# A change to a kernel

A Trainium2 kernel in raw Bass. Each change is traced through the code before it is run; then its result is given, and at the end why.

## The inputs

From the reference program:

~~~python
D_MODEL = 2048
BATCH = 1
SEQ = 256
DEPTH = 2
CHUNK = 64
N_A_LAYERS = DEPTH // 2
N_B_LAYERS = DEPTH - N_A_LAYERS
MEM_LEN = 256
MEM_HEADS = 4
MEM_WIDTH = D_MODEL // 4
MEM_HEAD_DIM = MEM_WIDTH // MEM_HEADS
MAIN_WIDTH = D_MODEL - MEM_WIDTH
SSM_HEAD_DIM = 64
SSM_HEADS = MAIN_WIDTH // SSM_HEAD_DIM
SSM_GROUPS = 4
SSM_STATE = 128
CONV_WIDTH = 4
SSM_CONV_DIM = MAIN_WIDTH + 2 * SSM_GROUPS * SSM_STATE
IN_A_WIDTH = MAIN_WIDTH + SSM_CONV_DIM + SSM_HEADS + MEM_WIDTH
DT_MIN = 1e-3
DT_MAX = 1e-1
ATTN_HEAD_DIM = 64
ATTN_HEADS = MAIN_WIDTH // ATTN_HEAD_DIM
KV_HEADS = 4
WINDOW = 128
WINDOW_CHUNKS = WINDOW // CHUNK
ROPE_THETA = 10000.0
IN_B_WIDTH = MAIN_WIDTH + MEM_WIDTH
KV_WIDTH = 2 * KV_HEADS * ATTN_HEAD_DIM
PEER_HEADS = 8
PEER_KEYS = 128
PEER_EXPERTS = PEER_KEYS * PEER_KEYS
PEER_QUERY_DIM = 128
PEER_TOPK = 16
PEER_BLOCK = 128
DEEPNORM_ALPHA = (2.0 * DEPTH) ** 0.25
DEEPNORM_BETA = (8.0 * DEPTH) ** -0.25
LN_EPS = 1e-5
RMS_EPS = 1e-5
~~~

The reference program's inputs, by name, type and shape:

~~~text
x: float32 [1, 256, 2048]
mem: float32 [1, 256, 2048]
positions: int32 [1, 256]
w_in_a: float32 [1, 2048, 4632]
conv_w: float32 [1, 4, 2560]
conv_b: float32 [1, 2560]
dt_bias: float32 [1, 24]
a_log: float32 [1, 24]
d_skip: float32 [1, 24]
ssm_norm_g: float32 [1, 1536]
w_kv_shared: float32 [2048, 512]
w_in_b: float32 [1, 2048, 2048]
attn_sinks: float32 [1, 24]
w_mem_kv: float32 [2, 2048, 1024]
w_out: float32 [2, 2048, 2048]
ln_g: float32 [2, 2, 2048]
ln_b: float32 [2, 2, 2048]
peer_wq: float32 [2, 2048, 1024]
peer_subkeys: float32 [2, 8, 2, 128, 64]
peer_u: float32 [2, 16384, 2048]
peer_v: float32 [2, 16384, 2048]
~~~

## The kernel

This version passes the check below. Parts that the changes do not touch are left out, as marked.

~~~python
import itertools
import concourse.bass as bass
from concourse import mybir
F32 = mybir.dt.float32
F32R = mybir.dt.float32r
U32 = mybir.dt.uint32
I32 = mybir.dt.int32
BF16 = mybir.dt.bfloat16
ALU = mybir.AluOpType
ACT = mybir.ActivationFunctionType
AX = mybir.AxisListType
P = 128
TOK = 256
NT = TOK // P
D = 2048
KC = D // P
PC = D // 2
RING = 4
QX = 4
CQ = KC // QX
# ... lines 21 to 31 left out
PEER_H = 8
KEYS = 128
TOPK = 16
UNITS = NT * PEER_H
# ... lines 36 to 41 left out
S_MEM, S_INA, S_OUT, S_WQ, S_EXP, S_INB = 16, 36, KC, PEER_H, KEYS, 20
# ... lines 43 to 57 left out
T_U0 = T_WQ0 + S_WQ
T_INB = T_U0 + S_EXP
T_WQ1 = T_INB + S_INB
T_U1 = T_WQ1 + S_WQ
# ... lines 62 to 73 left out
NS = 64
ND = TOK - NS
PAIRS = PEER_H * TOPK // 2
SLOTS = 3
BODY = 4
TRIPS_E = S_EXP // BODY
HEAD_TRIPS = 16
REP_TRIP = 7
WIDE = 8
SPREAD0, SPREAD_END = HEAD_TRIPS * BODY // WIDE, S_EXP // WIDE
QUADS = ND // 4
Q_TRIP = QUADS // (SPREAD_END - SPREAD0)
# ... lines 86 to 91 stand in the diff
assert sum(map(sum, UNIT_LOWS)) == 2 * (HEAD_TRIPS - 1) * BODY
assert sum(map(sum, UNIT_DOTS)) + len(DOT_PIECE) * (SPREAD_END - SPREAD0) == PAIRS
ACC_FROM, ACC_TO = 2, 119
class Chain:
    def __init__(self, eng, sem, settled=None):
        self.settled = settled
        self.eng, self.sem, self.n, self.loop = eng, sem, 0, None
# ... lines 99 to 124 left out
def build(nc, dram):
    ctxs = []
    def sem(name):
        c = nc.semaphore(name)
        ctxs.append(c)
        return c.__enter__()
# ... lines 131 to 142 left out
    xh, xl = xx[:, :, 0, :], xx[:, :, 1, :]
# ... lines 144 to 146 left out
    hring = sb("hring", [P, BODY, ND], F32)
    act_at = at[0]
    act_t = sb("act_t", [P, 2, ND], F32)
    act = sb("act", [P, 2, 2 * TOK], F32R)
    act_l, act_h = act[:, :, 0:TOK], act[:, :, TOK:2 * TOK]
    ffn_dup, ffn_l, ffn_h = act[:, :, 0:NS], act[:, :, NS:NS + ND], act[:, :, NS + ND:NS + 2 * ND]
# ... lines 153 to 160 left out
    hid = sb("hid", [P, PAIRS], F32)
    ident_r = sb("ident_r", [P, P], F32R)[:, :]
# ... lines 163 to 165 left out
    def A(off, *shape, dt=F32):
        n = 1
        for k in shape:
            n *= k
        assert off + n <= S_EXP * TOK
        v = arena[:, off:off + n]
        if dt is not F32:
            v = v.bitcast(dt)
        names = "abcd"[:len(shape)]
        if len(shape) == 1:
            return v
        return v.rearrange(f"p ({' '.join(names)}) -> p {' '.join(names)}",
                           **{c: k for c, k in zip(names[1:], shape[1:])})
    psc = nc.psum_tensor("ps", [P, 8, 512], F32)
    ctxs.append(psc)
    ps = psc.__enter__()
# ... lines 182 to 199 left out
    dtw_f = nc.alloc_sbuf_tensor_at("dtw_r", [P, (KC + 2) * 2 * SSM_HEADS], F32R, offset=arena_at + 4 * 31488)
# ... lines 201 to 208 left out
    vn1 = A(22672, NT, TOK)
# ... lines 210 to 213 left out
    ang = A(25872, 6, TOK)
    kvt_all = A(0, S_MEM, TOK)
    vn_spill = A(4096, 2, 512)
    xn = A(0, NT, D)
# ... lines 218 to 241 stand in the diff
    gate_s = sel_t[:, 0, 0:PAIRS]
    raw_full = [sem(f"raw_full{j}") for j in range(RING)]
    hi_ready, lo_ready, piece_used = sem("hi_ready"), sem("lo_ready"), sem("piece_used")
    evac_done, cross_out, fold_done = sem("evac_done"), sem("cross_out"), sem("fold_done")
# ... lines 246 to 252 left out
        sem(n) for n in ("dt_ready", "dtx_ready", "dte_ready", "dtl_in", "dtl_ready"))
# ... lines 254 to 265 left out
    acth_ready, actl_ready, act_ready = sem("acth_ready"), sem("actl_ready"), sem("act_ready")
    ident_ready = sem("ident_ready")
    var_ready, std_ready, rstd_ready = sem("var_ready"), sem("std_ready"), sem("rstd_ready")
    xn0_ready, xn1_ready = sem("xn0_ready"), sem("xn1_ready")
    xtr_ready, xta_ready = sem("xtr_ready"), sem("xta_ready")
    xtd_ready = sem("xtd_ready")
# ... lines 272 to 278 stand in the diff
    rot_ready, rope_done, kdup_ready, kdup_evac = (sem(n) for n in ("rot_ready", "rope_done", "kdup_ready", "kdup_evac"))
    vtr1_ready, vn1_ready = sem("vtr1_ready"), sem("vn1_ready")
    out_done = sem("out_done")
    xr_ready, xr_evac = sem("xr_ready"), sem("xr_evac")
# ... lines 283 to 285 left out
    gs_ready, hid_ready, hidg_ready = sem("gs_ready"), sem("hid_ready"), sem("hidg_ready")
    low_moved, up_moved = sem("low_moved"), sem("up_moved")
    dup_ready, xz_ready = sem("dup_ready"), sem("xz_ready")
# ... lines 289 to 291 left out
    h_dram, spill = dram["h"], dram["spill"]
# ... lines 293 to 297 left out
    def _(sp):
        def piece(src, row, p, j, first=False):
            if not first:
                sp.wait_ge(lo_ready, p - (RING - 1))
            sp.dma_start(raw[:, j, :], src[row, :, :]).then_inc(raw_full[j], 16)
# ... lines 303 to 312 left out
        for dst, name in ((ident_in, "ident"), (iota, "iota"), (par[:, 0:C_COLS], "cols")):
            sp.dma_start(dst, dram[name]).then_inc(consts_in, 16)
        sp.dma_start(par[:, C_COLS:R_EPS], dram["rows"].partition_broadcast(P)).then_inc(consts_in, 16)
        sp.dma_start(lcon[:, 0:2, :], dram["tri"]).then_inc(l0_in, 16)
        sp.dma_start(dtw[:, :, :], dram["dtw"]).then_inc(l0_in, 16)
        stream(w_in, RING, RING, 2 * S_MEM - RING)
        for q in range(QX):
            sp.wait_ge(x_ready, q + 1)
            load_x("xT", q)
        sp.wait_ge(vn_ready, 4)
        sp.dma_start(spill[:, 0:1024], kvt_all[:, 8:12, :]).then_inc(spill_done, 16)
        sp.dma_start(spill[:, 1024:2048], vn_spill[:, :, :]).then_inc(spill_done, 16)
        stream(w_in, P_INA, P_INA, 2 * (S_INA + S_OUT + S_WQ))
        def experts(layer, u0, v0):
            row0 = layer * 2 * S_EXP
            sp.wait_ge(x_ready, QX * (3 if layer == 0 else 5))
            sp.dma_start(subk[:, :, :], dram["subk"][layer, :, :, :]).then_inc(subk_in, 16)
            sp.dma_start(rep, dram["rep"]).then_inc(subk_in, 16)
            def v_piece(k, n, j):
                sp.wait_ge(lo_ready, k * 2 + (v0 + n - (RING - 1)))
                sp.dma_start(raw[:, j, :], v_in[k + (layer * S_EXP + n // 2), :, n % 2, :]).then_inc(raw_full[j], 16)
# ... lines 334 to 366 stand in the diff
        sp.wait_ge(x_ready, QX * 4)
        sp.dma_start(rcon[:, :, :], dram["rcon"]).then_inc(l1_in, 16)
        sp.dma_start(posi, dram["pos"].partition_broadcast(P)).then_inc(l1_in, 16)
        sp.wait_ge(spill_done, 32)
        sp.dma_start(kvt[:, 0:4, :], spill[:, 0:1024]).then_inc(l1_in, 16)
        sp.dma_start(vn[:, :, :], spill[:, 1024:2048]).then_inc(l1_in, 16)
        stream(w_in, P_INB - 4 * S_EXP + RING, P_INB + RING, 2 * (S_INB + S_OUT + S_WQ) - RING)
        experts(1, P_U1, P_V1)
        for q in range(QX):
            sp.wait_ge(xta_ready, 3 * 8 + 2 * (q + 1))
            sp.wait_ge(xtd_ready, 3 * 8 + 2 * (q + 1))
            sp.dma_start(dram["out"][:, q * CQ:(q + 1) * CQ, :], xt[:, q * CQ:(q + 1) * CQ, :]).then_inc(out_done, 16)
        sp.wait_ge(out_done, 16 * QX)
    @block.scalar
    def _(act):
        own = Chain(act, act_own)
        def hi(p, j, first=False):
# ... lines 384 to 388 left out
            nc.scalar.activation(wh[:, j, :], raw[:, j, :], ACT.Copy).then_inc(hi_ready, 1)
# ... lines 390 to 394 left out
        def t_stage(p0, t0, n, evac, lead_first=False, done=0):
            def close(k, bank, *pieces):
# ... lines 397 to 399 left out
                act.wait_ge(fold_done, k + (t0 + 1))
# ... lines 401 to 410 left out
        def take_side(p0, k, bank, n=TOK):
            act.wait_ge(piece_used, k * 2 + (p0 + 2))
            nc.scalar.activation(cross[:, 0:n], ps[:, bank, n:2 * n], ACT.Copy).then_inc(cross_out, 1)
        def copy_out(dst):
            def evac(k, bank):
                nc.scalar.activation(dst(k), ps[:, bank, 0:TOK], ACT.Copy).then_inc(evac_done, 1)
            return evac
        def n_stage(p0, n, source):
            with act.Fori(0, n // 2) as i:
                for s in range(2):
                    for e in range(2):
                        hi(i * RING + (p0 + 2 * s + e), 2 * s + e)
                    nc.scalar.activation(act_h[:, s, :], source(i, s), ACT.Copy).then_inc(acth_ready, 1)
        def split_input(n):
            for q in range(QX):
                act.wait_ge(memx_in[q], 16 * (n + 1))
                nc.scalar.activation(xh[:, q * CQ:(q + 1) * CQ, :], in_raw[:, q * CQ:(q + 1) * CQ, :],
                                     ACT.Copy).then_inc(xh_ready, 1)
        def attention(layer):
# ... lines 430 to 443 left out
            for i in range(len(groups) + 3):
                if i < len(groups):
                    exps(i, groups[i][0])
                if 0 <= i - 2 < len(groups):
# ... lines 448 to 451 left out
                    nc.scalar.activation(pt[:, g % 2, :, :, :], ps[:, 4:6, :].rearrange("p a (b c) -> p a b c", b=2),
                                         ACT.Copy).then_inc(pt_evac, 1)
                if 0 <= i - 3 < len(groups):
# ... lines 455 to 460 left out
                    else:
                        nc.scalar.activation(cat[:, MC + 2 * c:MC + 2 * c + 2, :],
                                             ps[:, 6 + g % 2, :].rearrange("p (a b) -> p a b", a=2),
                                             ACT.Copy, scale=1.0 / ALPHA).then_inc(o_evac, 1)
        def norm(n, p_end, p_next):
            if n < 3:
                ahead(p_next)
            if n % 2:
                for half in range(2):
                    act.wait_ge(piece_used, p_end - 1 + half)
                    nc.scalar.activation(y_tile[NS:P, half * PC:(half + 1) * PC],
                                         ps[0:NS, 2 * half:2 * half + 2, :].rearrange("p a b -> p (a b)"),
                                         ACT.Copy).then_inc(up_moved, 1)
# ... lines 474 to 482 left out
            for q in range(QX):
                b = 2 * q
                act.wait_ge(xtr_ready, 8 * n + b + 1)
                for c in (2 * b, 2 * b + 1):
                    gain, shift = C_LN + 2 * n * KC + c, C_LN + (2 * n + 1) * KC + c
# ... lines 488 to 490 left out
                if n < 3:
                    act.wait_ge(xta_ready, 8 * n + 2 * (q + 1))
                    act.wait_ge(xtd_ready, 8 * n + 2 * (q + 1))
                    nc.scalar.activation(xh[:, q * CQ:(q + 1) * CQ, :], xt[:, q * CQ:(q + 1) * CQ, :],
                                         ACT.Copy).then_inc(xh_ready, 1)
        def experts(layer, u0, v0, t0):
# ... lines 497 to 510 stand in the diff
                nc.scalar.activation(sel[:, 2, :], sel[:, 2, :], ACT.Exp).then_inc(ge_ready, 1)
            def trip(i, slabs, first=False, spread=False, spread_first=False, exp_at=None, final=False):
                for s in range(slabs):
                    if s == exp_at:
                        softmax_exp()
                    ahead = [] if final and s == slabs - 1 else [2 * s + 2, 2 * s + 3]
                    if first and s == 0:
                        ahead = [0, 1, 2, 3]
                    else:
                        take_side(u0, i * slabs + (s - 1), (s - 1) % 2, ND)
                    for n in ahead[:-1]:
                        hi(i * (2 * slabs) + (u0 + n), n % RING)
                    if not (first and s == 0):
                        gelu(i * slabs + (s - 1), s - 1)
                    for n in ahead[-1:]:
# ... lines 526 to 534 stand in the diff
                nc.scalar.activation(xrep[:, b * 512:(b + 1) * 512], ps[:, 2 + b, :], ACT.Copy).then_inc(xr_evac, 1)
            with act.Fori(1, HEAD_TRIPS - 1) as i:
                trip(i, BODY)
            trip(HEAD_TRIPS - 1, BODY, exp_at=2)
            for w in range(2):
                act.wait_ge(selt_ready, layer * 3 + w + 1)
                nc.scalar.activation(sel_t[:, w, :], ps[:, 2 + w, NS:TOK], ACT.Copy).then_inc(selt_evac, 1)
            for i in range(SPREAD0, SPREAD_END):
# ... lines 543 to 565 stand in the diff
        nc.scalar.activation(dtw_r[:, 0:KC, 0, :], dtw[:, :, :], ACT.Copy).then_inc(dtwh_ready, 1)
        nc.scalar.activation(dtw_r[:, KC:KC + 2, 0, :], dtw[:, 0:2, :], ACT.Copy).then_inc(dtwh_ready, 1)
        nc.scalar.activation(dtw_r[:, KC:KC + 2, 1, :], dtw[:, 0:2, :], ACT.Copy).then_inc(dtwh_ready, 1)
        for n in range(4):
            act.wait_ge(vtr_ready, n + 1)
            dst = vn[:, n, :] if n < 2 else vn_spill[:, n - 2, :]
            nc.scalar.activation(dst, ps[:, 2 + n, :], ACT.Copy).then_inc(vn_ready, 1)
        nc.scalar.activation(kvt[:, 0:4, :], kvt_all[:, 0:4, :], ACT.Copy).then_inc(vn_ready, 1)
# ... lines 574 to 587 left out
        nc.scalar.activation(adt_r[:, 0, :], dts[:, 6, :], ACT.Copy).then_inc(adth_ready, 1)
        for g in range(GROUPS):
            act.wait_ge(cb_ready, g + 1)
            nc.scalar.activation(cbm[:, g, P:2 * P], ps[:, 2 + g, P:2 * P], ACT.Copy).then_inc(cbo_ready, 1)
        act.wait_ge(evac_done, T_INA + S_INA)
# ... lines 593 to 628 left out
        for k in range(KV_HEADS):
            act.wait_ge(kdup_ready, k + 1)
            nc.scalar.activation(kdup[:, k, :], ps[:, 2 + k, 0:TOK], ACT.Copy).then_inc(kdup_evac, 1)
        act.wait_ge(vtr1_ready, 1)
        nc.scalar.activation(vn1[:, :, :], ps[:, 6, :].rearrange("p (a b) -> p a b", a=2), ACT.Copy).then_inc(vn1_ready, 1)
# ... lines 634 to 641 left out
    def _(pe):
        def mm(out, lhs, rhs, start, stop, **kw):
            return nc.tensor.matmul(out, lhs, rhs, start=start, stop=stop, **kw)
        def fold(slab, par_, t0=0):
# ... lines 646 to 648 left out
        def slab_t(piece, slab, par_, s4, first=False, x_from=None, then=None, lone=False, t0=0):
            if not first:
                pe.wait_ge(evac_done, slab - 1)
# ... lines 652 to 669 left out
        def t_stage(p0, t0, n, x_count):
# ... lines 671 to 676 left out
            with pe.Fori(1, n // 2) as i:
                for s in range(2):
                    slab_t(i * RING + (p0 + 2 * s), i * 2 + (t0 + s), s, s)
            fold(t0 + n - 1, 1)
        def slab_n(piece, chunk, s):
            pe.wait_ge(actl_ready, chunk + 1)
            for e in range(2):
                j = 2 * s + e
                pe.wait_ge(lo_ready, piece + (e + 1))
                for t in range(NT):
                    a_h, a_l = (a[:, s, t * P:(t + 1) * P] for a in (act_h, act_l))
                    for q in range(2):
                        out = ps[:, 4 * t + 2 * e + q, :]
                        w_hi, w_lo = (w[:, j, q * 512:(q + 1) * 512] for w in (wh, wl))
                        mm(out, a_h, w_hi, False, False, skip_group_check=True)
                        mm(out, a_h, w_lo, False, False, skip_group_check=True)
                    for q in range(2):
# ... lines 694 to 708 stand in the diff
        def slab_v(piece, chunk, dup, s):
            pe.wait_ge(actl_ready, chunk + 1)
            pe.wait_ge(dup_ready, dup)
            both, a_h, a_l = act[:, s, 0:2 * NS], ffn_h[:, s, NS:ND], ffn_l[:, s, NS:ND]
            for e in range(2):
                j = 2 * s + e
                pe.wait_ge(lo_ready, piece + (e + 1))
                for q in range(2):
                    w_hi, w_lo = (w[:, j, q * 512:(q + 1) * 512] for w in (wh, wl))
                    split, whole = ps[:, 2 * e + q, :], ps[:, 4 + 2 * e + q, :]
                    mm(split, both, w_hi, False, False, skip_group_check=True)
                    mm(split, both, w_lo, False, False, skip_group_check=True)
                    mm(whole, a_h, w_hi, False, False, skip_group_check=True)
                    mm(whole, a_h, w_lo, False, False, skip_group_check=True)
# ... lines 723 to 729 stand in the diff
        def to_dims(n):
            pe.wait_ge(xn0_ready, 2 * n + 1)
            pe.wait_ge(xn1_ready, 2 * n + 1)
            for b in range(8):
# ... lines 734 to 737 left out
                for c in range(2):
                    for t in range(NT):
# ... lines 740 to 792 left out
        def experts(layer, u0, v0, t0):
            pe.wait_ge(subk_in, 32 * (layer + 1))
            pe.wait_ge(evac_done, t0)
            for b in range(UNITS // 4):
                if b == 3:
                    pe.wait_ge(sc_evac, 4 * layer + 1)
                for u4 in range(4):
                    u = 4 * b + u4
                    t, h = u // PEER_H, u % PEER_H
                    for half in range(2):
                        rows = slice(64 * half, 64 * half + 64)
                        last = mm(ps[:, 2 + 2 * (b % 3) + half, u4 * P:(u4 + 1) * P],
                                  qt[rows, h, t * P:(t + 1) * P], subk[rows, h, :], True, True)
                last.then_inc(sc_ready, 1)
            def spread(q):
# ... lines 808 to 813 stand in the diff
                last.then_inc(g_ready, 1)
            def trip(i, slabs, first=False, spreads=False):
                for s in range(slabs):
                    then = None
                    if spreads:
                        def then(e, s=s):
                            if 2 * s + e in Q_PIECE:
                                spread((i - SPREAD0) * Q_TRIP + Q_PIECE.index(2 * s + e))
                    slab_t(i * (2 * slabs) + (u0 + 2 * s), i * slabs + (t0 + s), s % 2, s, then=then,
                           lone=first and s == 0, t0=NS)
            def replicate(values):
                mm(ps[:, 7, 0:P], rep, values, True, True).then_inc(rep_ready, 1)
            trip(0, BODY, first=True)
            pe.wait_ge(sc_evac, 4 * (layer + 1))
            for b in range(4):
                for c in range(4):
                    for r in range(2):
                        last = mm(ps[r * NS:(r + 1) * NS, 2 + b, c * P:(c + 1) * P], xt[:, 4 * b + c, 0:NS], ident,
                                  True, True)
                last.then_inc(xr_ready, 1)
            with pe.Fori(1, REP_TRIP) as i:
                trip(i, BODY)
            pe.wait_ge(sidx_ready, layer + 1)
            replicate(idx_f)
            with pe.Fori(REP_TRIP, HEAD_TRIPS) as i:
                trip(i, BODY)
            pe.wait_ge(sel_ready, layer + 1)
            pe.wait_ge(xr_evac, 4 * (layer + 1))
            for w in range(3):
                for t in range(NT):
                    last = nc.tensor.transpose(ps[:, (2, 3, 6)[w], t * P:(t + 1) * P], sel[:, w, t * P:(t + 1) * P],
                                               ident)
                last.then_inc(selt_ready, 1)
            pe.wait_ge(idx_ready, layer + 1)
# ... lines 848 to 858 stand in the diff
        pe.wait_ge(evac_done, T_MEM + S_MEM)
        for n in range(4):
            for h in range(MEM_HEADS):
                last = nc.tensor.transpose(ps[:, 2 + n, h * P:(h + 1) * P],
                                           kvt_all[:, 8 * (n // 2) + 4 + h, (n % 2) * P:(n % 2 + 1) * P], ident)
            last.then_inc(vtr_ready, 1)
        pe.wait_ge(dtw_ready, 1)
        for c in range(KC):
# ... lines 867 to 869 left out
            mm(ps[:, 6, 0:TOK], w, xh[:, c, :], c == 0, False)
            last = mm(ps[:, 6, 0:TOK], w, xl[:, c, :], False, c == KC - 1)
# ... lines 872 to 874 left out
        for t in range(NT):
# ... lines 876 to 881 left out
        mm(ps[:, 6, 64:88], strict, dts[:, 6, 0:24], True, True).then_inc(cs_ready, 1)
        pe.wait_ge(silu_done, 1)
        for g in range(GROUPS):
            b_t, c_t = xc[:, MC + g, :], xc[:, MC + GROUPS + g, :]
            mm(ps[:, 2 + g, 0:TOK], b_t[:, 0:P], c_t, True, True)
            mm(ps[:, 2 + g, TOK:TOK + P], b_t[:, P:TOK], c_t[:, P:TOK], True, True).then_inc(cb_ready, 1)
        pe.wait_ge(silu_done, 2)
        pe.wait_ge(evac_done, T_INA + S_INA)
# ... lines 890 to 900 left out
        def rows(h):
            if h >= 2:
                pe.wait_ge(ex_ready, h - 1)
            bank = ps[:, 6 + h % 2, :]
# ... lines 905 to 909 left out
            mm(bank[:, 2 * P:3 * P], ident_b, later_b, False, True, skip_group_check=True).then_inc(row_ready, 1)
# ... lines 911 to 941 left out
        pe.wait_ge(evac_done, T_INB + S_INB)
        for n in range(14):
# ... lines 944 to 946 left out
            mm(ps[:, n % 2, 0:TOK], rcon[:, 0, :], proj1[:, c, :], True, True).then_inc(rot_ready, 1)
        for k in range(KV_HEADS):
            pe.wait_ge(rope_done, 2)
            mm(ps[:, 2 + k, 0:TOK], rcon[:, 1 + k % 2, :], proj1[:, k // 2, :], True, True).then_inc(kdup_ready, 1)
# ... lines 951 to 966 left out
    def _(pool):
# ... lines 968 to 973 left out
        for layer in range(2):
            base = 2 * PAIRS * layer
            pool.wait_ge(evac_done, (T_U0, T_U1)[layer])
            nc.gpsimd.memset(xx[:, :, :, 0:NS].bitcast(F32), 0.0).then_inc(xz_ready, 1)
            pool.wait_ge(xz_ready, layer + 1)
# ... lines 979 to 981 left out
            for j in range(PAIRS):
                gather(v_rows, base + PAIRS + j, j)
                if j == SLOTS - 1:
                    pool.wait_ge(slot_free, base + PAIRS)
                    nc.gpsimd.memset(vacc[NS:P, :], 0.0).then_inc(vacc_ready, 1)
                    pool.wait_ge(vacc_ready, layer + 1)
    @block.vector
    def _(dve):
# ... lines 990 to 1007 left out
        def low_quarter(src, n, q):
            part = slice(q * CQ, (q + 1) * CQ)
# ... lines 1010 to 1012 left out
        def act_low(src, chunk, low_of, high_of):
            dve.wait_ge(acth_ready, chunk + 1)
            v.tensor_tensor(low_of, src, high_of.bitcast(F32), ALU.subtract).then_inc(actl_ready, 1)
# ... lines 1016 to 1021 left out
        def attention(layer):
            n0, groups = ATT0[layer], ATT[layer]
            def top(g):
                swa, c = groups[g]
                s, bank = (n0 + g) % 3, 2 * ((n0 + g) % 2)
# ... lines 1027 to 1045 left out
                v.tensor_scalar(negm, mx, -1.0, None, ALU.mult).then_inc(negm_ready, 1)
            def normalise(g):
# ... lines 1048 to 1055 left out
                v.tensor_tensor(ssb[:, s, :, :], ssb[:, s, :, :], den.unsqueeze(2).broadcast_to([P, 4, TOK]),
                                ALU.mult).then_inc(pn_ready, 1)
# ... lines 1058 to 1069 left out
        def norm(n, p_end, p_next):
# ... lines 1071 to 1092 left out
            v.tensor_scalar(lnmv[:, :, 5:6], lnmv[:, :, 0:1], -1.0, None, ALU.mult).then_inc(var_ready, 1)
# ... lines 1094 to 1099 left out
            v.tensor_tensor(lnmv[:, :, 4:5], lnmv[:, :, 5:6], lnmv[:, :, 3:4], ALU.mult).then_inc(rstd_ready, 1)
            for b in (0, 2):
                v.tensor_scalar(xn[:, 1, b * 512:(b + 2) * 512], ps[:, 4 + b:6 + b, :].rearrange("p a b -> p (a b)"),
                                lnmv[:, 1, 0:1], lnmv[:, 1, 3:4], ALU.subtract, ALU.mult).then_inc(xn1_ready, 1)
            for q in range(QX):
                b = 2 * q + 1
                dve.wait_ge(xtr_ready, 8 * n + b + 1)
                for c in (2 * b, 2 * b + 1):
                    gain, shift = C_LN + 2 * n * KC + c, C_LN + (2 * n + 1) * KC + c
                    v.tensor_scalar(xt[:, c, :], ps[:, b, (c % 2) * TOK:(c % 2 + 1) * TOK], par[:, gain:gain + 1],
                                    par[:, shift:shift + 1], ALU.mult, ALU.add).then_inc(xtd_ready, 1)
# ... lines 1111 to 1114 left out
        def experts(layer, u0, v0, c0):
            for b in range(UNITS // 4):
                dve.wait_ge(sc_ready, 4 * layer + b + 1)
                bank = 2 + 2 * (b % 3)
                v.tensor_copy(sc[:, 4 * b:4 * b + 4, :, :].rearrange("p u t k -> p t u k"),
                              ps[:, bank:bank + 2, :].rearrange("p t (u k) -> p t u k", u=4)).then_inc(sc_evac, 1)
# ... lines 1121 to 1132 left out
            def dot():
# ... lines 1134 to 1137 left out
                v.scalar_tensor_tensor(out=rows_u, in0=rows_u, scalar=1.0, in1=xrep, op0=ALU.mult, op1=ALU.mult,
                                       accum_out=hid[:, j:j + 1]).then_inc(slot_free, 1)
            def unit(i):
# ... lines 1141 to 1193 left out
                if head:
# ... lines 1195 to 1197 left out
                    if i == PEER_H:
                        v.scalar_tensor_tensor(out=idx_f, in0=sel[:, 0, 0:P], scalar=float(KEYS), in1=sel[:, 1, 0:P],
                                               op0=ALU.mult, op1=ALU.add).then_inc(sidx_ready, 1)
# ... lines 1201 to 1203 left out
            for i in range(UNITS + 1):
                if i == PEER_H + 2:
# ... lines 1206 to 1208 left out
                    own.mark(v.tensor_scalar(idx[0:NS, :], ps[0:NS, 7, 0:PAIRS], float(layer * KEYS * KEYS), None, ALU.add))
                    own.sync()
                    v.tensor_scalar(idx[NS:P, :], ps[NS:P, 7, PAIRS:2 * PAIRS], float(layer * KEYS * KEYS), None,
# ... lines 1212 to 1214 left out
            v.tensor_copy(gsm[:, 0, 0:1], iota[:, 0:1]).then_inc(gd_ready, 1)
            low(1)
            dve.wait_ge(ge_ready, layer + 1)
            gates = sel[:, 2, :].rearrange("p (u k) -> p u k", k=TOPK)
            own.mark(v.tensor_reduce(gsm[:, 0, :], gates, AX.X, ALU.add))
            low(1)
            own.sync()
            own.link(v.tensor_scalar(gsm[:, 0, :], gsm[:, 0, :], ALPHA, None, ALU.mult))
            own.mark(v.reciprocal(gsm[:, 1, :], gsm[:, 0, :]))
            low(1)
# ... lines 1225 to 1233 stand in the diff
                row1 = hot[:, q % 2, 0]
                gate = ps[:, 6, NS + 4 * q:NS + 4 * q + 4].unsqueeze(2).broadcast_to([P, 4, P])
                v.tensor_tensor(row1, row1, gate, ALU.mult).then_inc(hot_ready, 1)
            for i in range(SPREAD_END - SPREAD0):
                for n in range(2 * WIDE):
                    low(1)
                    if i == 0 and n == 1:
                        dve.wait_ge(selt_evac, 2 * layer + 2)
                        dve.wait_ge(selt_ready, 3 * layer + 3)
                    if n + 1 in Q_PIECE:
                        spread(i * Q_TRIP + Q_PIECE.index(n + 1))
                    if n in DOT_PIECE:
                        dot()
            assert next(at_piece) == 2 * S_EXP and next(at_dot) == PAIRS
            dve.wait_ge(slot_free, PAIRS * (2 * layer + 1))
            v.tensor_copy(gsm_s, iota[:, 0:1]).then_inc(hid_ready, 1)
            dve.wait_ge(rep_ready, 2 * layer + 2)
            dve.wait_ge(hot_ready, (layer + 1) * QUADS)
# ... lines 1252 to 1269 stand in the diff
                    own.link(v.tensor_tensor(hid[:, :], hid[:, :], gate_s, ALU.mult))
                    dve.wait_ge(vacc_ready, layer + 1)
                due = min(PAIRS, max(0, k + 1 - ACC_FROM) * PAIRS // (ACC_TO - ACC_FROM + 1))
                for j in range(done, due):
# ... lines 1274 to 1276 left out
                    v.scalar_tensor_tensor(out=vacc, in0=rows_v, scalar=hid[:, j:j + 1], in1=vacc,
                                           op0=ALU.mult, op1=ALU.add).then_inc(slot_free, 1)
# ... lines 1279 to 1286 left out
        v.tensor_copy(ident_r, ident_in).then_inc(ident_ready, 1)
# ... lines 1288 to 1291 left out
        v.tensor_tensor(dtw_r[:, 0:KC, 1, :], dtw[:, :, :], dtw_r[:, 0:KC, 0, :].bitcast(F32), ALU.subtract).then_inc(dtw_ready, 1)
# ... lines 1293 to 1316 left out
        with dve.Fori(0, 4) as i:
            own.enter(i, 0, FIVE * CONV_W)
            dve.wait_ge(evac_done, i * FIVE + (T_INA + FIVE))
# ... lines 1320 to 1344 left out
        for g in range(GROUPS):
            dve.wait_ge(cbo_ready, g + 1)
            v.tensor_tensor(cbm[:, g, :].rearrange("p (a b) -> p a b", a=3)[:, 0:3:2, :],
                            ps[:, 2 + g, 0:384].rearrange("p (a b) -> p a b", a=3)[:, 0:3:2, :],
                            lcon[:, 0, :].unsqueeze(1).broadcast_to([P, 2, P]), ALU.mult).then_inc(cbm_ready, 1)
# ... lines 1350 to 1369 left out
        def gate_y(c):
# ... lines 1371 to 1374 left out
            v.tensor_tensor(cat[:, c, :], cat[:, c, :], proj[:, XBC_C + c, LPAD:LPAD + TOK],
                            ALU.mult).then_inc(y_done, 1)
        for h in range(SSM_HEADS):
# ... lines 1378 to 1382 left out
            v.tensor_tensor(mt[:, s, :], ex[:, s, :], cbm[:, h // 6, :], ALU.mult).then_inc(m_ready, 1)
# ... lines 1384 to 1424 left out
        dve.wait_ge(evac_done, T_INB + S_INB)
# ... lines 1426 to 1464 left out
def kernel(x, mem, positions, w_in_a, conv_w, conv_b, dt_bias, a_log, d_skip, ssm_norm_g, w_kv_shared, w_in_b,
# ... lines 1466 to 1511 left out
    for k, a in arrays.items():
        dram[k[3:]] = nc.dram_tensor(k, a.shape, mybir.dt.from_np(a.dtype), kind="ExternalInput").ap()
    dram["out"] = nc.dram_tensor("out_x", (P, KC, TOK), F32, kind="ExternalOutput").ap()
    dram["h"] = nc.dram_tensor("h_scratch", (S_EXP, P, ND), F32, kind="Internal").ap()
    dram["spill"] = nc.dram_tensor("kv_scratch", (P, 2048), F32, kind="Internal").ap()
# ... lines 1517 to 1520 left out
~~~

## The check

Each version is built for the chip and then run in the instruction-level simulator with its race detector on. The run must end, and the outputs must be finite and agree with the reference within bounds. A version can fail by a data race, a semaphore race, a deadlock, NaN or inf, wrong values, a read of memory that it has not written, or a refusal by the build. The simulator fills memory that was never written with NaN and refuses most reads of bytes that still belong to an earlier tile. The race detector takes semaphore waits and drains, with what follows from them, as order. Queue order serves between TensorE's matmuls and transposes, except in the row-tile case below; on another engine it does not order a compute instruction's write after an earlier compute instruction's read, whatever the distance. It also counts as data races, when nothing orders them, two engines on one PSUM bank and 32-partition quadrant, reads included; two matmuls from different row tiles of one tiling mode into one bank and quadrant; and two Pool instructions in which different Q7 cores both read or both write the same 16 partitions, the cores being counted from each operand's start partition. A wait on an engine's compute instruction covers its earlier compute instructions. Most reads of SBUF or PSUM bytes last written under another tensor's name are refused, padding included.

## Change 1, to the kernel above

~~~diff
--- before.py
+++ after.py
@@ -86,6 +86,7 @@
 Q_PIECE = (2, 4, 7, 10, 12, 15)
 DOT_PIECE = (2, 5, 8, 10, 13, 15)
 HOUT = 2
+KEPT = HEAD_TRIPS * BODY
 assert Q_TRIP == len(Q_PIECE) and QUADS * 4 == ND
 UNIT_LOWS = [(1, 1, 1, 1, 1, 1, 0)] * PEER_H + [(1, 1, 1, 1, 1, 2, 1), (1, 2, 1, 2, 1, 2, 1)] * (PEER_H // 2)
 UNIT_DOTS = [(0,) * 7] * (PEER_H + 2) + [(0, 0, 0, 0, 0, 0, 1)] + [(0, 0, 1, 0, 1, 0, 1)] * 5
@@ -218,24 +219,25 @@
     xt = A(4096, KC, TOK)
     lnst = A(20200, NT, 4, 6)
     lnmv = A(20300, NT, 8)
-    sc = A(0, UNITS, 2, KEYS)
     qt = A(8192, PEER_H, TOK)
     subk = A(10240, PEER_H, KEYS)
-    sw = A(11264, 2, 2, KEYS)
-    top_v = A(11776, 2, TOPK)
-    top_i = A(11808, 2, TOPK, dt=U32)
-    top_f = A(11840, 2, TOPK)
-    cand = A(11872, 2, TOPK, TOPK)
-    best_v = A(12384, TOPK)
-    best_i = A(12400, 3, TOPK, dt=U32)
-    best_f = A(12448, 2, TOPK)
-    pick = A(12480, 2 * TOPK, TOPK)
-    sel = A(12992, 3, UNITS * TOPK)
-    gsm = A(13760, 2, UNITS)
+    sc = A(12288, UNITS, 2, KEYS)
+    sw = A(16384, 2, 2, KEYS)
+    top_v = A(16896, 2, TOPK)
+    top_i = A(16928, 2, TOPK, dt=U32)
+    top_f = A(16960, 2, TOPK)
+    cand = A(16992, 2, TOPK, TOPK)
+    best_v = A(17504, TOPK)
+    best_i = A(17520, 3, TOPK, dt=U32)
+    best_f = A(17568, 2, TOPK)
+    pick = A(17600, 2 * TOPK, TOPK)
+    sel = A(18112, 3, UNITS * TOPK)
+    gsm = A(18880, 2, UNITS)
     gsm_s = par[:, R_EPS + 1:R_EPS + 2]
-    gate_of = A(0, KEYS, ND)
-    rep = A(13800, P)
-    idx_f = A(13952, P)
+    rep = A(18944, P)
+    idx_f = A(19072, P)
+    h_kept = A(0, KEPT, ND)
+    gate_of = A(KEPT * ND, S_EXP - KEPT, ND)
     gbuf = [A(S_EXP * ND + j * D, D) for j in range(SLOTS)]
     xrep = A(S_EXP * ND + SLOTS * D, D)
     vacc, y_tile, low_t = xrep, xrep, gbuf[0]
@@ -272,7 +274,7 @@
     sc_ready, sc_evac = sem("sc_ready"), sem("sc_evac")
     gd_ready, ge_ready, sel_ready, selt_ready, selt_evac = (
         sem(n) for n in ("gd_ready", "ge_ready", "sel_ready", "selt_ready", "selt_evac"))
-    hot_ready, g_ready, g_evac = sem("hot_ready"), sem("g_ready"), sem("g_evac")
+    hot_ready, g_ready, g_evac, g_mul = (sem(n) for n in ("hot_ready", "g_ready", "g_evac", "g_mul"))
     h_stored = [sem(f"h_stored{j}") for j in range(HOUT)]
     h_loaded = [sem(f"h_loaded{j}") for j in range(BODY)]
     trig_in, trig_ready, cossin_ready = sem("trig_in"), sem("trig_ready"), sem("cossin_ready")
@@ -334,33 +336,35 @@
             def store(k, j):
                 sp.wait_ge(evac_done, k + ((T_U0, T_U1)[layer] + 1))
                 sp.dma_start(h_dram[k, :, :], hring[:, j % HOUT, :]).then_inc(h_stored[j % HOUT], 16)
-            def u_trip(i, first):
+            def u_trip(i, stored=()):
                 for j in range(BODY):
                     for n in (2 * j, 2 * j + 1):
                         piece(u_in, i * (2 * BODY) + (row0 + n), i * (2 * BODY) + (u0 + n), n % RING)
-                    if not first or j == BODY - 1:
+                    if j in stored:
                         store(i * BODY + (j - 3), j + 1)
-            u_trip(0, True)
-            with sp.Fori(1, TRIPS_E) as i:
-                u_trip(i, False)
+            with sp.Fori(0, HEAD_TRIPS) as i:
+                u_trip(i)
+            u_trip(HEAD_TRIPS, stored=(3,))
+            with sp.Fori(HEAD_TRIPS + 1, TRIPS_E) as i:
+                u_trip(i, stored=range(BODY))
             for k in range(S_EXP - 3, S_EXP):
                 store(k, k)
-            for n in range(RING):
-                v_piece(0, n, n)
-            for j in range(HOUT):
-                sp.wait_ge(h_stored[j], 16 * (layer + 1) * (S_EXP // HOUT))
-            for j in range(BODY):
-                sp.dma_start(hring[:, j, :], h_dram[j, :, :]).then_inc(h_loaded[j], 16)
-            for n in range(RING, 2 * BODY):
-                v_piece(0, n, n % RING)
-            def v_trip(i):
+            def v_trip(i, loaded=False):
                 for j in range(BODY):
-                    sp.wait_ge(act_ready, i * BODY + (layer * S_EXP + j - BODY + 1))
-                    sp.dma_start(hring[:, j, :], h_dram[i * BODY + j, :, :]).then_inc(h_loaded[j], 16)
+                    if loaded:
+                        sp.wait_ge(act_ready, i * BODY + (layer * (S_EXP - KEPT) - KEPT + j - BODY + 1))
+                        sp.dma_start(hring[:, j, :], h_dram[i * BODY + j, :, :]).then_inc(h_loaded[j], 16)
                     for n in (2 * j, 2 * j + 1):
                         v_piece(i * BODY, n, n % RING)
-            with sp.Fori(1, S_EXP // BODY) as i:
+            v_trip(0)
+            for j in range(HOUT):
+                sp.wait_ge(h_stored[j], 16 * (layer + 1) * ((S_EXP - KEPT) // HOUT))
+            for j in range(BODY):
+                sp.dma_start(hring[:, j, :], h_dram[KEPT + j, :, :]).then_inc(h_loaded[j], 16)
+            with sp.Fori(1, HEAD_TRIPS + 1) as i:
                 v_trip(i)
+            with sp.Fori(HEAD_TRIPS + 1, TRIPS_E) as i:
+                v_trip(i, loaded=True)
         experts(0, P_U0, P_V0)
         for j in range(RING):
             piece(w_in, P_INB - 4 * S_EXP + j, P_INB + j, j)
@@ -497,14 +501,17 @@
             def gelu(k, j):
                 j %= 2
                 act.wait_ge(fold_done, k + (t0 + 1))
-                stores = (k - j) * (16 // HOUT) + layer * 16 * (S_EXP // HOUT)
-                if not (isinstance(k, int) and stores == 0):
-                    act.wait_ge(h_stored[j], stores)
-                nc.scalar.activation(hring[:, j, :], ps[:, j, 0:ND], ACT.Gelu).then_inc(evac_done, 1)
-            def gates_out(q, k):
+                kept = not isinstance(k, int) or k < KEPT
+                if not kept:
+                    stores = layer * ((S_EXP - KEPT) // HOUT) + (k - KEPT) // HOUT
+                    if stores:
+                        act.wait_ge(h_stored[j], 16 * stores)
+                nc.scalar.activation(h_kept[:, k, :] if kept else hring[:, j, :], ps[:, j, 0:ND],
+                                     ACT.Gelu).then_inc(evac_done, 1)
+            def gates_out(q):
                 act.wait_ge(g_ready, q + (layer * QUADS + 1))
-                nc.scalar.activation(gate_of[:, :, bass.ds(q * 4, 4)].rearrange("p i t -> p t i"),
-                                     ps[:, 2 + k % 4, :].rearrange("p (t i) -> p t i", t=4),
+                nc.scalar.activation(gate_of[:, :, 4 * q:4 * q + 4].rearrange("p i t -> p t i"),
+                                     ps[:, 2 + q % 4, :].rearrange("p (t i) -> p t i", t=4)[:, :, KEPT:],
                                      ACT.Copy).then_inc(g_evac, 1)
             def softmax_exp():
                 act.wait_ge(gd_ready, layer + 1)
@@ -526,9 +533,9 @@
                         hi(i * (2 * slabs) + (u0 + n), n % RING)
                     for k in range(Q_TRIP) if spread else ():
                         if Q_PIECE[k] // 2 + 1 == s:
-                            gates_out((i - SPREAD0) * Q_TRIP + k, 2 * (i % 2) + k)
+                            gates_out((i - SPREAD0) * Q_TRIP + k)
                     if spread and s == 0 and not spread_first:
-                        gates_out((i - SPREAD0) * Q_TRIP - 1, 2 * ((i + 1) % 2) + Q_TRIP - 1)
+                        gates_out((i - SPREAD0) * Q_TRIP - 1)
             trip(0, BODY, first=True)
             for b in range(4):
                 act.wait_ge(xr_ready, 4 * layer + b + 1)
@@ -543,23 +550,31 @@
                 trip(i, WIDE, spread=True, spread_first=i == SPREAD0, final=i == SPREAD_END - 1)
             take_side(u0, S_EXP - 1, 1, ND)
             gelu(S_EXP - 1, S_EXP - 1)
-            gates_out(QUADS - 1, QUADS - 1)
-            act.wait_ge(hid_ready, layer + 1)
-            nc.scalar.activation(hid[:, :], hid[:, :], ACT.Gelu).then_inc(hidg_ready, 1)
-            def v_trip(i):
+            gates_out(QUADS - 1)
+            def v_trip(i, kept):
                 for s in range(2):
                     for e in range(2):
                         hi(i * RING + (v0 + 2 * s + e), 2 * s + e)
-                    act.wait_ge(act_ready, i * 2 + (layer * S_EXP + s + 1))
-                    nc.scalar.activation(ffn_h[:, s, :], act_t[:, s, :], ACT.Copy).then_inc(acth_ready, 1)
-                    nc.scalar.activation(ffn_dup[:, s, :], act_t[:, s, 0:NS], ACT.Copy).then_inc(dup_ready, 1)
+                    if kept:
+                        source = h_kept[:, i * 2 + s, :]
+                    else:
+                        act.wait_ge(act_ready, i * 2 + (layer * (S_EXP - KEPT) - KEPT + s + 1))
+                        source = act_t[:, s, :]
+                    nc.scalar.activation(ffn_h[:, s, :], source, ACT.Copy).then_inc(acth_ready, 1)
+                    nc.scalar.activation(ffn_dup[:, s, :], source[:, 0:NS], ACT.Copy).then_inc(dup_ready, 1)
+            act.wait_ge(g_mul, QUADS * (layer + 1))
+            v_trip(0, True)
+            act.wait_ge(hid_ready, layer + 1)
+            nc.scalar.activation(hid[:, :], hid[:, :], ACT.Gelu).then_inc(hidg_ready, 1)
             last = S_EXP // 2 - 2
-            with act.Fori(0, last) as i:
-                v_trip(i)
+            with act.Fori(1, KEPT // 2) as i:
+                v_trip(i, True)
+            with act.Fori(KEPT // 2, last) as i:
+                v_trip(i, False)
             act.wait_ge(slot_free, 2 * PAIRS * (layer + 1))
             nc.scalar.activation(low_t[0:NS, :], vacc[NS:P, :], ACT.Copy).then_inc(low_moved, 1)
             for i in range(last, S_EXP // 2):
-                v_trip(i)
+                v_trip(i, False)
         split_input(0)
         t_stage(P_MEM, T_MEM, S_MEM, copy_out(lambda k: kvt_all[:, k, :]), lead_first=True)
         act.wait_ge(l0_in, 32)
@@ -694,15 +709,16 @@
                         last = mm(ps[:, 4 * t + 2 * e + q, :], a_l, wh[:, j, q * 512:(q + 1) * 512], False, False,
                                   skip_group_check=True)
                 last.then_inc(piece_used, 1)
-        def inject():
-            for t in range(NT):
-                for c in range(KC):
-                    out = ps[:, 4 * t + c // 4, (c % 4) * P:(c % 4 + 1) * P]
-                    x_h, x_l = (x[:, c, t * P:(t + 1) * P] for x in (xh, xl))
-                    mm(out, x_h, ident_r, c % 4 == 0, False, skip_group_check=True)
-                    mm(out, x_l, ident_r, False, False, skip_group_check=True)
+        def inject(bank):
+            t = bank // 4
+            for k in range(4):
+                out = ps[:, bank, k * P:(k + 1) * P]
+                x_h, x_l = (x[:, bank % 4 * 4 + k, t * P:(t + 1) * P] for x in (xh, xl))
+                mm(out, x_h, ident_r, k == 0, False, skip_group_check=True)
+                mm(out, x_l, ident_r, False, False, skip_group_check=True)
         def n_stage(k, p0, c0, n):
-            inject()
+            for bank in range(8):
+                inject(bank)
             with pe.Fori(0, n // 2) as i:
                 for s in range(2):
                     slab_n(i * RING + (p0 + 2 * s), i * 2 + (c0 + s), s)
@@ -723,7 +739,6 @@
                     last = mm(whole, a_l, w_hi, False, False, skip_group_check=True)
                 last.then_inc(piece_used, 1)
         def v_stage(layer, p0, c0):
-            inject()
             with pe.Fori(0, S_EXP // 2) as i:
                 for s in range(2):
                     slab_v(i * RING + (p0 + 2 * s), i * 2 + (c0 + s), i * 2 + (layer * S_EXP + s + 1), s)
@@ -808,6 +823,7 @@
                 pe.wait_ge(hot_ready, q + (layer * QUADS + 1))
                 if layer or q >= 4:
                     pe.wait_ge(g_evac, q + (layer * QUADS - 3))
+                    pe.wait_ge(g_mul, q + (layer * QUADS - 3))
                 for t in range(4):
                     last = mm(ps[:, 2 + q % 4, t * P:(t + 1) * P], hot[:, q % 2, 1, t, :], hot[:, q % 2, 0, t, :],
                               True, True)
@@ -848,11 +864,19 @@
             replicate(sel[:, 2, 0:P])
             for i in range(SPREAD0, SPREAD_END):
                 trip(i, WIDE, spreads=True)
+            pe.wait_ge(xz_ready, layer + 1)
+            pe.wait_ge(gs_ready, layer + 1)
+            inject(7)
+            inject(6)
+            pe.wait_ge(evac_done, t0 + S_EXP - 1)
+            inject(0)
             fold(t0 + S_EXP - 1, 1, NS)
+            for q in range(QUADS - 4, QUADS):
+                pe.wait_ge(g_evac, layer * QUADS + q + 1)
+                pe.wait_ge(g_mul, layer * QUADS + q + 1)
+                inject(2 + q % 4)
             pe.wait_ge(evac_done, t0 + S_EXP)
-            pe.wait_ge(g_evac, (layer + 1) * QUADS)
-            pe.wait_ge(gs_ready, layer + 1)
-            pe.wait_ge(xz_ready, layer + 1)
+            inject(1)
             v_stage(layer, v0, (layer + 1) * S_OUT + layer * S_EXP)
         pe.wait_ge(consts_in, 64)
         t_stage(P_MEM, T_MEM, S_MEM, 1)
@@ -1225,9 +1249,16 @@
             own.sync()
             v.tensor_tensor(gates, gates, gsm[:, 1, :].unsqueeze(2).broadcast_to([P, UNITS, TOPK]),
                             ALU.mult).then_inc(sel_ready, 1)
+            def gate_kept(q):
+                dve.wait_ge(g_ready, q + (layer * QUADS + 1))
+                if q == 0:
+                    dve.wait_ge(evac_done, (T_U0, T_U1)[layer] + KEPT)
+                part = h_kept[:, :, 4 * q:4 * q + 4].rearrange("p i t -> p t i")
+                v.tensor_tensor(part, part, ps[:, 2 + q % 4, :].rearrange("p (t i) -> p t i", t=4)[:, :, 0:KEPT],
+                                ALU.mult).then_inc(g_mul, 1)
             def spread(q):
-                if layer or q >= 2:
-                    dve.wait_ge(g_ready, q + (layer * QUADS - 1))
+                if q >= 2:
+                    gate_kept(q - 2)
                 quad = slice(4 * q, 4 * q + 4)
                 own.link(v.tensor_tensor(hot[:, q % 2], iota.unsqueeze(1).unsqueeze(1).broadcast_to([P, 2, 4, P]),
                                          sel_t[:, :, quad].unsqueeze(3).broadcast_to([P, 2, 4, P]), ALU.is_equal))
@@ -1252,18 +1283,25 @@
             own.mark(v.tensor_copy(gate_s[0:NS, :], ps[0:NS, 7, 0:PAIRS]))
             own.sync()
             v.tensor_copy(gate_s[NS:P, :], ps[NS:P, 7, PAIRS:2 * PAIRS]).then_inc(gs_ready, 1)
+            for q in (QUADS - 2, QUADS - 1):
+                gate_kept(q)
             dve.wait_ge(g_evac, (layer + 1) * QUADS)
+            dve.wait_ge(g_mul, (layer + 1) * QUADS)
             done = 0
             for k in range(S_EXP):
                 s = k % 2
-                n = layer * S_EXP + k
-                dve.wait_ge(h_loaded[k % BODY], 16 * (n // BODY + 1))
-                dve.wait_ge(actl_ready, c0 + k - 1)
-                v.tensor_tensor(act_t[:, s, :], hring[:, k % BODY, :], gate_of[:, k, :], ALU.mult).then_inc(act_ready, 1)
+                n = layer * (S_EXP - KEPT) + k - KEPT
+                source = h_kept[:, k, :] if k < KEPT else act_t[:, s, :]
+                if k >= KEPT:
+                    dve.wait_ge(h_loaded[k % BODY], 16 * (n // BODY + 1))
+                    dve.wait_ge(actl_ready, c0 + k - 1)
+                    v.tensor_tensor(source, hring[:, k % BODY, :], gate_of[:, k - KEPT, :],
+                                    ALU.mult).then_inc(act_ready, 1)
                 for e in range(2):
                     lo(v0 + 2 * k + e, (2 * k + e) % RING)
-                dve.wait_ge(act_ready, n + 1)
-                act_low(act_t[:, s, :], c0 + k, ffn_l[:, s, :], ffn_h[:, s, :])
+                if k >= KEPT:
+                    dve.wait_ge(act_ready, n + 1)
+                act_low(source, c0 + k, ffn_l[:, s, :], ffn_h[:, s, :])
                 if k == ACC_FROM:
                     dve.wait_ge(hidg_ready, layer + 1)
                     dve.wait_ge(gs_ready, layer + 1)
~~~

### Trace

1. Hunks in order.
- `KEPT = 64`.
- Arena: `sc` to `gsm`, `rep`, `idx_f` move to 12288..19200; new `h_kept` at 0, shape [64,192]; `gate_of` at 12288, shape [64,192].
- New semaphore `g_mul`.
- Sync: stores and loads of `h_dram` only for slabs 64..127; new counts on `h_stored`, `h_loaded`, `act_ready`.
- Scalar `gelu`: slabs below 64 go to `h_kept`; `gates_out(q)` reads `ps[:, 2 + q % 4]`, columns 64..127 of each 128.
- Scalar trip: `gates_out` loses its second argument.
- Scalar `v_trip(i, kept)`: comes after a new wait on `g_mul`, reads `h_kept` or `act_t`.
- Tensor `inject(bank)` per bank; `n_stage` loops over 8 banks.
- `v_stage` loses `inject()`.
- Tensor `spread` gains a wait on `g_mul`.
- Tensor tail: injects into banks 7, 6, 0, 2..5, 1 with new waits.
- Vector: new `gate_kept(q)` reads `ps[:, 2 + q % 4]`, columns 0..63 of each 128, multiplies into `h_kept`, increments `g_mul`.
- Vector tail: `gate_kept(46)`, `gate_kept(47)`, source chosen by `k < KEPT`.

2. Constants: ND = 192, QUADS = 48, SPREAD0 = 16·4/8 = 8, SPREAD_END = 16, Q_TRIP = 6 = `len(Q_PIECE)`. `h_kept` spans 0..12288, `gate_of` 12288..24576, `gbuf` starts at 128·192 = 24576. The arena does not grow, and every offset is below 32768.

3. Is `h_kept` written over live data? It covers `xt` (4096..8192), `qt` (8192..10240) and `subk` (10240..11264).
- `qt` begins at slab 8192/192 = 42, `subk` at slab 53. Their readers are the score matmuls, which Tensor issues before `trip(0)`. The gelu of slab 42 waits `fold_done` ≥ 43 + t0, raised by a later Tensor instruction, a matmul, and a wait on an engine's compute instruction covers its earlier compute instructions. Closed.
- `xt` begins at slab 21 (4032..4224). Its reader, the `xr_ready` matmuls, is issued right after slabs 0..3, before the fold of slab 21. The same wait closes it.
- Slabs 0..20 overlap `xn`, whose last readers are in lines left out.

4. Sync counts, layer 0. `u_trip(16, stored=(3,))` stores slab 64+3−3 = 64 from slot (3+1)%2 = 0; gelu(64) writes slot 0. Trip 17 stores 65..68, trip 31 stores 121..124, the tail 125..127. That is 64 stores, 32 per slot, 512 counts, equal to `16 * (layer + 1) * 32`. gelu(66) waits `h_stored[0]` ≥ 16, the store of 64; gelu(127) waits `h_stored[1]` ≥ 16·31. For loads, trip 17, j = 0 waits `act_ready` ≥ 68 − 64 − 4 + 1 = 1, the multiply of slab 64 that frees slot 0. Vector at k = 68 has n = 4 and waits `h_loaded[0]` ≥ 32. These agree.

5. The gate banks. Tensor `spread(q)` writes `ps[:, 2 + q % 4, t * P:(t + 1) * P]` on all 128 partitions and does `last.then_inc(g_ready, 1)`. The old bank index 2(i%2)+k equals q mod 4, since 6(i−8) mod 4 = 2(i%2), so the new `q % 4` names the same bank. Reuse is guarded: `spread(4)` waits `g_evac` ≥ 1 and `g_mul` ≥ 1 before rewriting bank 2.

6. Each bank now has two readers on two engines. Are they ordered against each other?
- Scalar `gates_out(q)`: `act.wait_ge(g_ready, q + (layer * QUADS + 1))`, then an activation reading `ps[:, 2 + q % 4, :]`.
- Vector `gate_kept(q)`: `dve.wait_ge(g_ready, q + (layer * QUADS + 1))`, for q = 0 also `evac_done` ≥ T_U0 + 64, then a `tensor_tensor` reading the same bank on all four quadrants.
- Scalar's only wait on `g_mul` comes after `gates_out(QUADS - 1)`. Vector's only wait on `g_evac` comes after its last `gate_kept`. No direct edge exists.

7. Is there an indirect edge? Layer 0, i = 8, bank 2, q = 0.
- Scalar, s = 2: `take_side`, `hi(70)`, `gelu(65)`, `hi(71)`, then `gates_out(0)`, since 2//2 + 1 = 2. At s = 3 come `hi(72)`, `hi(73)`, `gates_out(1)`, `gates_out(2)` follows at s = 4.
- Vector, loop i = 0: `spread` runs where n + 1 is in `Q_PIECE`: q = 0 at n = 1, q = 1 at n = 3, q = 2 at n = 6. So `gate_kept(0)` follows the `low(1)` of n = 6. Local piece numbers within the trip: Scalar issues hi of local pieces 6 and 7 at s = 2. The low of local piece 6, if aligned with n, needs `hi_ready` for piece 6 only, issued before `gates_out(0)`. The body of `low` and its piece counter are left out; the assertion `next(at_piece) == 2 * S_EXP` after the loop, with 16 lows per trip over 8 trips, fixes n = 6 of trip 0 at piece 256 − 128 + 6 = 134, local piece 6. The global numbers above are therefore hi(134), hi(135).
- The wait `evac_done` ≥ T_U0 + 64 covers gelu(63) only, far earlier.
- Tensor route: `g_ready` ≥ 1 comes from `spread(0)`, which waits no `g_evac`.
So Vector's read does not follow Scalar's. In the other direction, `gates_out(0)` is preceded by waits on `fold_done` for slab 65, `piece_used` up to piece 132 and ring waits for earlier pieces, all resting on lows before n = 6, hence before `gate_kept(0)`. Neither read follows the other.

8. A later quad for comparison: `gate_kept(1)` runs in `spread(3)` at n = 9, after the low of piece 9, whose hi Scalar issues at s = 3 before `gates_out(1)`. Again the edge falls just short. The tail pair is plainer: after `gs_ready`, Vector runs `gate_kept(47)` on bank 5 with only `g_ready` ≥ 48, while Scalar runs `gates_out(47)` with the same wait.

9. The columns are disjoint, 0..63 against 64..127 of each group. The Trainium skill, "PSUM — Partial Sum Buffer", states that a ScalarE read and a VectorE read on one bank and quadrant collide even at disjoint columns, and that guarding goes by bank and quadrant. The check counts this case, reads included. The pair of step 7 is an unordered bank conflict.

10. Remaining places.
- Deadlock: Tensor `spread(q)` needs `g_mul` ≥ q − 3, given by `gate_kept(q−4)` inside Vector `spread(q−2)`, which precedes the `hot_ready` for q. No cycle.
- `inject(7)` follows `gs_ready`; `inject(6)` follows the `hot_ready` ≥ 48 wait in `spread(47)`. `inject(0)` waits for gelu(126), `inject(1)` for gelu(127).
- `gate_of` covers `sc` to `idx_f`; its first write follows `g_ready` ≥ 1, issued on Tensor after `replicate(sel[:, 2, 0:P])`.
- `gate_kept` has one PSUM input and a float32 SBUF output, which is legal. `h_kept[:, k, :]` with a loop register resembles no refused form in the printed lines; the indexing code is not printed.

11. Weighing. Counts, layout and injects close. The missing order between `gates_out(q)` and `gate_kept(q)` holds on every schedule and is met first at q = 0, bank 2, layer 0, before any output exists. A refusal over register-indexed `h_kept` would come earlier but has no printed support. The forecast is a data race by PSUM bank conflict.

Verdict before the run: it fails with a data race (chance of passing: 6 in 100).

### Result

The version failed with a data race.

~~~text
PsumBankConflict: PSUM bank conflict (core 0): Activation READ(ps) and the earlier DVE READ(ps) both use PSUM bank 2, partitions 0-31, and nothing orders them: the earlier instruction is DVE instruction #968 and engine Activation is only synchronized with DVE instructions through #964.
Prior Instruction I-16522 : DVE TensorTensor wait:S[evac_done]>=124 out=[dt.float32@arena_49_set:[[32768, 128], [1, 4], [192, 64]]] in=[dt.float32@arena_49_set:[[32768, 128], [1, 4], [192, 64]], dt.float32@ps_set+1024:[[4096, 128], [128, 4], [1, 64]]] op=AluOpType.mult  update:S[g_mul]++1
Current Instruction I-2019 : ACT Activation wait:S[g_ready]>=1 out=[dt.float32@arena_49_set+12288:[[32768, 128], [1, 4], [192, 64]]] in=[dt.float32@ps_set+1088:[[4096, 128], [128, 4], [1, 64]], 0, 1, 0] func=ActivationFunctionType.Copy  update:S[g_evac]++1
~~~

## Trying a fix

Steps 6 and 7 found this. Activation I-2019, waiting only `g_ready` ≥ 1, is `gates_out(0)`; DVE I-16522, with `evac_done` ≥ 124, is `gate_kept(0)`. Both read bank 2. A repair needs an edge for every quad: `gate_kept(q)` must follow `g_evac` ≥ q + layer·QUADS + 1, the final pair included.

~~~diff
--- before.py
+++ after.py
@@ -1252,4 +1252,5 @@
             def gate_kept(q):
                 dve.wait_ge(g_ready, q + (layer * QUADS + 1))
+                dve.wait_ge(g_evac, q + (layer * QUADS + 1))
                 if q == 0:
                     dve.wait_ge(evac_done, (T_U0, T_U1)[layer] + KEPT)
~~~

Scalar's read now precedes Vector's, and `spread(q + 4)` on Tensor still waits for both before rewriting the bank. The risk is a deadlock. `gate_kept(0)` sits after the low of local piece 6, while `gates_out(0)` likely needs lows only through piece 4; the other positions keep a similar margin. At the end `gs_ready` precedes the new waits, so the last fold can proceed. A fault hidden in the later half remains possible. Chance of passing: 84 in 100.

The patched version passed the check.

The run confirms that this one wait orders each pair of bank reads and ends without deadlock; it was not run on a chip. It cures the fault and keeps both readers and the split of the gates. The fix text says that `gate_kept(q)` "must follow" `g_evac`; the rule asks only for an order between the two reads, and the opposite order was not tried. What it gives up is Vector's freedom to read a quad before Scalar has copied it. The forecast's "likely needs lows only through piece 4" and "similar margin" rested on the left-out bodies of `hi` and `slab_t`. No other printed place needs mending.

## Why change 1 failed

The rule that decides the case comes from the Trainium skill, "PSUM — Partial Sum Buffer": two engines must be kept apart per bank and quadrant, reads and disjoint columns included. A shared wait on the matmul gives no such order. In the earlier kernel `gates_out` was the only printed reader of the gates in these banks, so there was no second read to order.

A run on the chip would go wrong where the reads overlap: by that page they raise a collision error and mostly return wrong data.

The trace in hindsight. Steps 6, 7 and 9 decided it. Step 7 wrote "`hi(70)`" and "`hi(71)`", corrected there to 134 and 135; "`hi(72)`, `hi(73)`" stayed uncorrected and are 8·16 + 8 = 136 and 137. Step 7 rested on the left-out bodies of `low`, `hi` and `slab_t`; the message confirms that Scalar is not ordered after Vector's read. The "`piece_used` up to piece 132" of step 7 is a count: `take_side` for slab 65 waits for 132 pieces, numbers 0 to 131, which leaves its conclusion standing. Step 3 left the readers of `xn` to unprinted lines, and its "Slabs 0..20" omits slab 21, whose 4032..4096 also lies in `xn`. Its "Its reader" for `xt` passes over the copy of `xt` into `xh` that Scalar makes in `norm`. The patched version keeps the layout, the injects and the register-indexed `h_kept`, so those doubts are settled for the check. The failing run stopped before the tail pair of step 8; the `g_evac` wait covers it.

To carry over. When a change lets two engines access one PSUM bank and quadrant, as when the evacuation is split between ScalarE and VectorE, check that one access is ordered after the other's completion, by a direct wait or through a chain of waits; a shared wait on the matmul and disjoint columns do not keep them apart.
